# A change to a kernel

A Trainium2 kernel in Tile. Each change is traced through the code before it is run; then its result is given, and at the end why.

## The inputs

From the reference program:

~~~python
D_MODEL = 1024
BATCH = 1
SEQ = 256
DEPTH = 1
GRID_W = 64
N_MEM = 256
EPS = 1e-6
ATT_HEADS = 8
ATT_KV_HEADS = 2
ATT_HEAD_DIM = 64
ATT_WIDTH = ATT_HEADS * ATT_HEAD_DIM
KV_WIDTH = ATT_KV_HEADS * ATT_HEAD_DIM
ROPE_THETA = 10000.0
Q_BLOCK = 128
SGU_GROUPS = 4
SGU_WIDTH = 512
SGU_GROUP_CH = SGU_WIDTH // SGU_GROUPS
SGU_CHUNK = 128
IN_COLS = ATT_WIDTH + 2 * KV_WIDTH + 2 * SGU_WIDTH + 2 * D_MODEL
X_HEADS = 4
X_HEAD_DIM = 128
X_WIDTH = X_HEADS * X_HEAD_DIM
N_GROUPS = 4
EXPERTS_PER_GROUP = 4
N_EXPERTS = N_GROUPS * EXPERTS_PER_GROUP
TOP_K = 2
D_EXPERT = 512
DEPTH_2 = 2
N_MIXERS = 4
HEADS_PER_GROUP = 4
GROUP_WIDTH = D_MODEL // N_MIXERS
HD = GROUP_WIDTH // HEADS_PER_GROUP
MIX_WIDTH = N_MIXERS * GROUP_WIDTH
NSA_HEADS = HEADS_PER_GROUP
NSA_CMP_LEN = 32
NSA_CMP_STRIDE = 16
NSA_CMP_HIDDEN = 4 * HD
NSA_SEL_LEN = 64
NSA_TOPK = 16
NSA_WINDOW = 512
DIFF_HEADS = HEADS_PER_GROUP
DIFF_QK_DIM = HD // 2
DIFF_V_DIM = HD
GLA_HEADS = HEADS_PER_GROUP
HG_DK = HD
def setup_inputs(seed=0):
    out = dict(first_inputs(seed))
    for name, value in second_inputs(seed + 1).items():
        if name != "x":
            out[name + "_2"] = value
    return out
def setup_inputs(seed=0):
    import zlib
    import numpy as np
    out = dict(_drawn_inputs(seed))
    spreads = {}
    factors = {'nsa_qk_gain_2': 3.591,
     'diff_qk_gain_2': 3.562,
     'gla_norm_2': 2.947,
     'hgrn_norm_2': 3.634,
     'ple_norm_2': 19.249,
     'diff_lambda_2': 2.776,
     'diff_norm_2': 4.055}
    for name, (base, spread) in spreads.items():
        noise = np.random.default_rng([zlib.crc32(name.encode()), seed]).standard_normal(out[name].shape)
        drawn = base * np.exp(spread * noise) if base else spread * noise
        out[name] = __import__('jax').numpy.asarray(drawn.astype(out[name].dtype))
    for name, factor in factors.items():
        out[name] = (out[name] * factor).astype(out[name].dtype)
    return out
~~~

## The kernel

This version passes the check below. Parts that the changes do not touch are left out, as marked.

~~~python
import math
from contextlib import ExitStack, contextmanager
from functools import partial
from types import SimpleNamespace
import numpy as np
import concourse.bass as bass
import concourse.tile as tile
from concourse import mybir
from concourse._compat import with_exitstack
F32 = mybir.dt.float32
F32R = mybir.dt.float32r
BF16 = mybir.dt.bfloat16
# ... lines 13 to 19 left out
D = 1024
# ... lines 21 to 30 left out
def _constants():
# ... lines 32 to 44 left out
        same = (r[:, None] // (2 * lv)) == (r[None, :] // (2 * lv))
# ... lines 46 to 52 left out
    cc, ss = np.cos(ang), np.sin(ang)
    c["cos"] = np.repeat(cc, 2, 1).reshape(2, 128, 64).transpose(1, 0, 2).reshape(128, 128)
    sg = np.stack([-ss, ss], -1).reshape(S, 64)
# ... lines 56 to 92 left out
MIX1 = dict(t8=5, t4=8, early=("rows", "qk", "sq", "w_sT", "v", "k_z"))
MIX2 = dict(t8=3, g3=3, g2=2, f4=2, qn=1, early=("at", "g3", "ld", "zg", "zh", "gqt", "gkt", "gb", "pt"))
_QPERM = np.concatenate([np.arange(h * 64, h * 64 + 64) for p in range(4) for h in (p, p + 4)])
def _layout(i):
# ... lines 97 to 122 left out
    for l in range(2):
        off = np.cumsum([0] + _IN2)
        w = i["w_in_2"][l]
        (nq, kc, vc, ks, vs, kw, vw, ng, dq, dk, dv, gq, gk, gv, glr, gog, rq, rf, ri, rog) = (
            w[:, a0:a1] for a0, a1 in zip(off[:-1], off[1:]))
        a[f"w_in2_{l}"] = _cols(cat([rf, gq, gk, rq, nq, ks, kw, vs, vw, dq, dk, dv, gv, ri, gog, rog], 1), 256)
# ... lines 129 to 165 left out
class _Prog:
    def __init__(self, ctx, tc, io, dump):
# ... lines 168 to 191 left out
        self.ss = self.cp.tile([128, 2, 4], F32, name="ss_x")
        self.ss_n, self.gates = 0, []
# ... lines 194 to 201 left out
        self.junk = self.cp.tile([128, D], BF16, name="junk")
    @contextmanager
    def phase(self, name, hl, raw=0, early=(), **counts):
# ... lines 205 to 223 left out
    def t8(self, name, dt=F32):
        return self.sp.tile([128, 2048], dt, name=name, tag="t8", bufs=self.counts["t8"])
# ... lines 226 to 234 left out
        w = self.raws[self.turn_of % len(self.raws)].tile([128, 2048], F32, name="raw")
# ... lines 236 to 240 left out
            w = self.base.tile([128, 2048], F32, name="raw")
            self.nc.sync.dma_start(w[:, :ap.shape[1]], ap)
            self.ahead.append(w)
    def split(self, src):
# ... lines 245 to 252 left out
        if self.gates:
            self.behind((hi, lo), self.gates.pop(0))
# ... lines 255 to 259 left out
        tiles = [self.split(w[:, i * n:(i + 1) * n]) for i in range(2)]
        def at(k, c0=0, c1=cols):
# ... lines 262 to 264 left out
    def behind(self, ins, last):
        for i, to in zip(ins, last):
            if not to:
                continue
            self.tc.add_manual_dep(i.ins, to.ins.name, mybir.DependencyInfo(
                mybir.DependencyClass.NoSync, mybir.DependencyReason.DATA), reason="issue order")
# ... lines 271 to 281 left out
    def rsqrt(self, dst, src, mul, add, n, pool=False):
        nc = self.nc
        v = self.sp.tile([128, 64], F32, name="rs_v")
        nc.vector.tensor_scalar(v[:, :n], src, mul, add, op0=ALU.mult, op1=ALU.add)
# ... lines 286 to 296 left out
    def zero(self, t, to=0.0):
        self.behind((self.nc.gpsimd.memset(t, to),), (self.rs_ins,))
    def squares(self, c, n, ts=(0, 1)):
        w = D // n
        for t in ts:
            ins = self.nc.scalar.activation(self.junk[:, :w], self.x[:, t, c * w:(c + 1) * w], AF.Square,
                                            accum_out=self.ss[:, t, c:c + 1])
        self.ss_n = n
        return ins
    def scaled(self, x, ss):
        rs = self.sp.tile([128, 2], F32, name="rs")
        self.rsqrt(rs, ss, 1.0 / D, EPS, 2)
        return self.scale_by(x, rs)
    def scale_by(self, x, rs):
        nc = self.nc
        xs = self.t8("xs").rearrange("p (t d) -> p t d", t=2)
        for c in range(2):
            sl = slice(c * 512, (c + 1) * 512)
            for t in range(2):
                nc.vector.tensor_scalar(xs[:, t, sl], x[:, t, sl], rs[:, t:t + 1], None, op0=ALU.mult)
        return xs
    def sum_x(self):
# ... lines 319 to 321 left out
        ss = self.sp.tile([128, 2], F32, name="ss")
        self.nc.vector.tensor_reduce(ss, self.ss[:, :, :self.ss_n], axis=AX.X, op=ALU.add)
        return ss
    def rms_x(self):
        return self.scaled(self.x, self.sum_x())
    def rstd_x(self):
        rs = self.sp.tile([128, 2], F32, name="rs")
        self.rsqrt(rs, self.sum_x(), 1.0 / D, EPS, 2)
        return rs
    def rms_scale(self, x):
        ss = self.sp.tile([128, 2], F32, name="ss")
        for t in range(2):
            self.nc.scalar.activation(self.junk, x[:, t], AF.Square, accum_out=ss[:, t:t + 1])
        return self.scaled(x, ss)
# ... lines 336 to 341 left out
    def transposed(self, xs, gain, pool=None):
        nc = self.nc
        hi = self.t8("xth", F32R).rearrange("p (k t) -> p k t", k=8)
        lo = self.t8("xtl", F32R).rearrange("p (k t) -> p k t", k=8)
        pool = pool or self.psC
        for k2 in range(4):
            ps = self.bank(pool, "ps_tr").rearrange("p (k t) -> p k t", k=2)
            for k in range(2):
                for t in range(2):
                    nc.tensor.transpose(ps[:, k, t * 128:(t + 1) * 128],
                                        xs[:, t, (2 * k2 + k) * 128:(2 * k2 + k + 1) * 128], self.ident)
# ... lines 353 to 355 left out
        self.gates = [()] * 2 + [ins] * 8
        return hi, lo
    def half_out(self, w, ps, xt, g, i):
# ... lines 359 to 364 left out
        if i == 1:
            xs = self.x[:, :, g * 256:(g + 1) * 256]
            nc.vector.tensor_tensor(xs, xs, ps, op=ALU.add)
# ... lines 368 to 374 left out
    def attend(self, sc):
# ... lines 376 to 380 left out
        for t in range(2):
            nc.scalar.activation(pr[:, t], sc[:, t], AF.Exp, bias=mx[:, t:t + 1], accum_out=sm[:, t:t + 1])
        nc.vector.reciprocal(sm, sm)
        nc.scalar.mul(pr[:, 0], pr[:, 0], sm[:, 0:1])
# ... lines 385 to 389 left out
    def mixer1(self):
# ... lines 391 to 406 left out
        def mem_norm():
            mem = self.t8("mem").rearrange("p (t d) -> p t d", t=2)
# ... lines 409 to 466 left out
        def rotate():
            qk = v.qk
            ssq = self.sp.tile([128, 2, 10], F32, name="ssq")
            for t in range(2):
                sq = self.sp.tile([128, 10, 64], F32, name="sq")
                nc.scalar.activation(sq.rearrange("p h d -> p (h d)"), qk[:, t], AF.Square)
                nc.vector.tensor_reduce(ssq[:, t], sq, axis=AX.X, op=ALU.add)
            rq = self.sp.tile([128, 2, 10], F32, name="rq")
            self.rsqrt(rq.rearrange("p t h -> p (t h)"), ssq.rearrange("p t h -> p (t h)"), 1.0 / 64, EPS, 20, True)
            qk4 = qk.rearrange("p t (h d) -> p t h d", d=64)
            nc.vector.tensor_tensor(qk4, qk4, rq[:, :, :, None].to_broadcast([128, 2, 10, 64]), op=ALU.mult)
# ... lines 478 to 489 left out
        def turn_qk():
# ... lines 491 to 498 left out
            for p2 in range(2):
                ps = self.turned(lambda c, t: qk[:, t, (2 * p2 + c) * 128:(2 * p2 + c + 1) * 128], "ps_qt", self.psS)
                nc.scalar.mul(v.q_t[:, 2 * p2:2 * p2 + 2], ps, 0.125)
        def head(h):
# ... lines 503 to 513 left out
            for k in range(2):
                for i, a in enumerate((v.p_t, p_t)):
                    sl = slice(64 * i, 64 * i + 64)
                    nc.tensor.matmul(o[sl], v.v[:, k, sl], a[:, k], start=k == 0, stop=k == 1)
            self.split_evac(v.ot[0][:, p], v.ot[1][:, p], o)
        def unit_mix(g2):
# ... lines 520 to 533 left out
            sl = slice(2 * g2, 2 * g2 + 2)
            nc.vector.tensor_tensor(tmp, tmp, v.u_t[:, sl], op=ALU.mult)
            self.split_evac(v.st[0][:, sl], v.st[1][:, sl], tmp)
        def gate(g):
            if g == 0:
                v.gates = [self.t8("gates").rearrange("p (m a t) -> p m a t", m=4, a=2) for _ in range(2)]
            nc.scalar.activation(v.gates[g % 4 // 2][:, 2 * (g % 2):2 * (g % 2) + 2, g // 4], cols_of(v.xt, w_in[7 + g], "ps_g"),
                                 AF.Tanh, scale=0.5)
        def merge(mm):
            g, m = divmod(mm, 4)
            if mm == 0:
                v.mg = [self.t8("mg" + a, F32R).rearrange("p (k t) -> p k t", k=8) for a in "hl"]
# ... lines 546 to 551 left out
            nc.vector.scalar_tensor_tensor(tmp, v.gates[g][:, m], 1.0, ps, op0=ALU.add, op1=ALU.mult)
# ... lines 553 to 565 left out
        def cross_q(g):
# ... lines 567 to 569 left out
            nc.scalar.mul(v.q_t[:, 2 * g:2 * g + 2], cols_of(v.xt, io["w_cq"][g], "ps_cq"), 128 ** -0.5)
# ... lines 571 to 579 left out
        def cross_out(i):
# ... lines 581 to 583 left out
            for g in range(2):
                w = self.split(v.wc[g][:, i * 1024:(i + 1) * 1024])
                for t in range(2):
# ... lines 587 to 589 left out
                    if i == 1:
                        xs = self.x[:, t, g * 512:(g + 1) * 512]
                        nc.vector.tensor_tensor(xs, xs, v.pc[g][t], op=ALU.add)
# ... lines 593 to 663 left out
        before = self.c("before").bitcast(BF16)
# ... lines 665 to 670 left out
    def split_rows(self, rs):
# ... lines 672 to 674 left out
        for t in range(2):
            for c in range(2):
                sl = slice(c * 512, (c + 1) * 512)
                hi = nc.scalar.activation(h[:, t, sl], self.x[:, t, sl], AF.Copy, scale=rs[:, t:t + 1])
                if t + c == 0:
                    self.behind((hi,), self.xt_ins)
        def low(t, c, last=None):
            sl = slice(c * 512, (c + 1) * 512)
            ins = nc.vector.scalar_tensor_tensor(l[:, t, sl], self.x[:, t, sl], rs[:, t:t + 1], h[:, t, sl].bitcast(F32),
                                                 op0=ALU.mult, op1=ALU.subtract)
            self.behind((ins,), (last,))
            return ins
        return (h, l), low, hi
    def gate_splits(self, rows, low, ev):
        self.last_ev = ev[7]
        self.gates = [(rows, low), (rows, ev[0][1]), (rows, ev[2][1]), (ev[1][0], ev[4][1]), (ev[4][0], ev[6][1]), ev[7]]
# ... lines 691 to 694 left out
            nc.tensor.matmul(ps, self.c("before").bitcast(BF16)[:, 128:], mask[:, t], start=t == 0, stop=t == 1)
# ... lines 696 to 700 left out
    def overflow(self, flag, parts, gain, comb, rk, n, rows, nf, gu, down):
# ... lines 702 to 704 left out
        some = nc.values_load(flag[0:1, 0:1])
        raws, self.raws, ahead, self.ahead = self.raws, [r for r in self.raws if r is not self.base], self.ahead, []
        with tc.If(some > 0):
            idr = self.sp.tile([128, 128], F32R, name="idr", bufs=1)
            nc.vector.tensor_copy(idr, self.ident)
            xt = (self.t8("xo") if nf > 1 else self.sp.tile([128, 4096], F32, name="xo", tag="t16"))[:, :2048].rearrange("p (k t) -> p k t", k=8)
# ... lines 711 to 720 left out
            with tc.For_i(0, n, 1) as e:
# ... lines 722 to 724 left out
                for f in range(nf):
# ... lines 726 to 735 left out
                    ht = (self.t8("hto") if nf > 1 else self.sp.tile([128, 4096], F32, name="hto", tag="t16"))[:, :1024].rearrange("p (k t) -> p k t", k=4)
                    for m in range(2):
                        sl = slice(2 * m, 2 * m + 2)
                        nc.scalar.activation(ht[:, sl], acc[0][m], AF.Silu)
                        nc.vector.tensor_tensor(ht[:, sl], ht[:, sl], acc[1][m], op=ALU.mult)
# ... lines 741 to 757 left out
    def moe1(self):
        nc, io = self.nc, self.io
        gain = self.gcols[:, 3]
        rs = self.rstd_x()
        ps = self.logits(gain, self.w_r[0], 20, self.sp.tile([128, 4096], F32, name="x_t", tag="t16")[:, :2048])
        lg = self.small("lg", 2, 20)
        for t in range(2):
            nc.vector.scalar_tensor_tensor(lg[:, t], ps[:, t], rs[:, t:t + 1], self.b_r, op0=ALU.mult, op1=ALU.add)
        parts, low, rows = self.split_rows(rs)
# ... lines 767 to 774 left out
        for t in range(2):
            ins = nc.vector.scalar_tensor_tensor(groups(mask)[:, t], r[:, t, 1:], 1.5, selb[:, t], op0=ALU.is_lt, op1=ALU.mult)
# ... lines 777 to 791 left out
        def places(g):
            oh = self.sp.tile([128, 2, 4, 2, 64], F32R, name="oh")
            for t in range(2):
                ins = nc.vector.tensor_tensor(oh[:, t], self.c("slots")[:, None, None, :64].to_broadcast([128, 4, 2, 64]),
                                        rk[:, t, 4 * g:4 * g + 4, None, None].to_broadcast([128, 4, 2, 64]), op=ALU.is_equal)
                if g:
                    self.behind((ins,), self.last_ev[1:])
# ... lines 799 to 823 left out
                w = self.weights(io["w_gu1"][e, a, c], 4)
                for k in range(4):
                    for n in range(2):
                        nc.tensor.matmul(ps, xe[:, 4 * c + k, e % 4], w(k)[n], start=c + k + n == 0,
                                         stop=c == 1 and k == 3 and n == 1)
                self.fill()
            sb = self.sp.tile([128, 512], F32, name="gu_sb", bufs=3)
            nc.scalar.copy(sb, ps)
            st["gu", e, a] = sb
        def hidden(e):
            pt = self.bank(self.psB if e == 15 else self.psC, "ps_gt").rearrange("p (a f s) -> p a f s", a=2, f=4)
            for a in range(2):
                for f in range(4):
                    nc.tensor.matmul(pt[:, a, f], st["gu", e, a][:, f * 128:(f + 1) * 128], fold, start=True, stop=True)
            sg = self.sp.tile([128, 4, 64], F32, name="sg")
            nc.scalar.activation(sg, pt[:, 0], AF.Silu)
            nc.vector.tensor_tensor(sg, sg, pt[:, 1], op=ALU.mult)
            ht = self.sp.tile([128, 4, 2, 64], F32R, name="ht")
            nc.scalar.copy(ht[:, :, 0], sg)
            nc.vector.tensor_tensor(ht[:, :, 1], sg, ht[:, :, 0].bitcast(F32), op=ALU.subtract)
            st["ht", e] = ht
        def down(e):
            ht = st["ht", e]
            for c in range(2):
                w = self.weights(io["w_d1"][e, c], 4)
                ps = self.bank(self.psC, "ps_d")
                for k in range(4):
                    for n in range(2):
                        nc.tensor.matmul(ps, ht[:, k], w(k)[n], start=k + n == 0, stop=k == 3 and n == 1)
                if _whole(e):
                    o = [self.sp.tile([128, 512], F32, name="oe", bufs=4)]
                    nc.scalar.mul(o[0], ps, st["oht", e][1])
                else:
                    o = [self.sp.tile([128, 512], F32R, name="oe" + n, bufs=2) for n in "hl"]
                    self.split_evac(o[0], o[1], ps, st["oht", e][1])
                st["o", e, c] = o
        def scatter(e):
            for c in range(2):
                for t in range(2):
                    for n, o in enumerate(st["o", e, c]):
                        nc.tensor.matmul(y[2 * t + c], st["oht", e][0][:, t * 128:(t + 1) * 128], o,
                                         start=e + n == 0, stop=e == 15 and n + 1 == len(st["o", e, c]))
        self.gate_splits(rows, low(1, 1, places(0)), [gather(0, k) for k in range(8)])
        flag = self.overflow_flag(mask, 16, 64)
        def second(e):
            up(e, 1)
            self.side.append(partial(turn, e))
            if e == 15:
                self.fill(99)
            if e < 12:
                if e % 4 == 0:
                    places(e // 4 + 1)
                self.side += [partial(gather, e // 4 + 1, k) for k in range(8) if k // 3 == e % 4]
        def first(e):
            if e % 4 == 3:
                self.fill(99)
            up(e, 0)
        parts_of = {"u": first, "v": second, "h": hidden, "d": down, "s": scatter}
        for e in range(18):
            for n, lag in _TURN:
                if 0 <= e - lag < 16:
                    parts_of[n](e - lag)
        for t in range(2):
            for c in range(2):
                xs = self.x[:, t, c * 512:(c + 1) * 512]
                nc.vector.tensor_tensor(xs, xs, y[2 * t + c], op=ALU.add)
                self.squares(c, 2, (t,))
        w = io["w_in2_0"].rearrange("g p k c -> g p (k c)")
        self.load_ahead(io["g_final"].broadcast_to([128, D]), w[3], w[4], w[5])
        self.overflow(flag, parts, gain, comb, rk, 16, 64, 1,
                      lambda e, f, a, c: io["w_gu1"][bass.ds(e, 1), a, c].rearrange("o p k c -> (o p) (k c)"),
                      lambda e, f, c: io["w_d1"][bass.ds(e, 1), c].rearrange("o p k c -> (o p) (k c)"))
        self.dump("x3", self.x)
    def norm2(self, l, gain):
        nc = self.nc
        if not self.first_norm:
            return self.transposed(self.rms_x(), gain)
        self.first_norm = False
        nc, x = self.nc, self.x
        g = self.load(self.io["g_final"].broadcast_to([128, D]), D)
        ss = self.sum_x()
        rs, rq = (self.sp.tile([128, 2], F32, name="rs") for _ in range(2))
        self.rsqrt(rs, ss, 1.0 / D, EPS, 2)
        u = self.t8("u").rearrange("p (t d) -> p t d", t=2)
        for c in range(2):
            for t in range(2):
                sl = slice(c * 512, (c + 1) * 512)
                nc.vector.tensor_tensor(u[:, t, sl], x[:, t, sl], g[:, sl], op=ALU.mult)
                nc.scalar.activation(self.junk[:, :512], u[:, t, sl], AF.Square, accum_out=self.ss[:, t, c:c + 1])
        su = self.sp.tile([128, 2], F32, name="ss")
        nc.vector.tensor_reduce(su, self.ss[:, :, :2], axis=AX.X, op=ALU.add)
        nc.vector.tensor_tensor(rq, rs, rs, op=ALU.mult)
        nc.vector.tensor_tensor(su, su, rq, op=ALU.mult)
        self.rsqrt(rq, su, 1.0 / D, EPS, 2)
        nc.vector.tensor_tensor(rq, rq, rs, op=ALU.mult)
        xs = self.scale_by(u, rq)
        xt = self.transposed(xs, gain)
# ... lines 921 to 927 stand in the diff
        n = x.shape[2]
        r = self.sp.tile([128, 2, n // d], F32, name=name, bufs=1)
        for t in range(2):
            sq = self.sp.tile([128, 512], F32, name="hsq", tag="pr", bufs=3)
            nc.scalar.activation(sq[:, :n], x[:, t], AF.Square)
            nc.vector.tensor_reduce(r[:, t], sq[:, :n].rearrange("p (h d) -> p h d", d=d), axis=AX.X, op=ALU.add)
        f = r.rearrange("p t h -> p (t h)")
        self.rsqrt(f, f, 1.0 / d, EPS, 2 * n // d, pool)
        return r
    def mixer2(self, l):
        nc, io = self.nc, self.io
        one = lambda name, *shape: self.sp.tile([128, *shape], F32, name=name, bufs=1)
        rows = one("rows2", _R2W)
        nc.sync.dma_start(rows, io[f"rows2_{l}"].broadcast_to([128, _R2W]))
        row = lambda n: rows[:, _R2[n][0]:_R2[n][0] + _R2[n][1]]
        gc = one("gc", 6)
        nc.sync.dma_start(gc, io[f"gc_{l}"])
        gq = one("gq", 2)
        wg2 = self.sp.tile([16, 128], F32, name="wg2", bufs=1)
        nc.sync.dma_start(wg2, io[f"w_gate2_{l}"])
        cw2 = one("cw2", 2, 2, 64)
        nc.sync.dma_start(cw2, io[f"cmp_w2_{l}"])
        pos = one("pos", 2, 16)
        nc.sync.dma_start(pos, io[f"cmp_pos_{l}"])
        xt = self.norm2(l, self.gcols[:, 4 + 3 * l])
        for o, i, f in ((gq[:, 0:1], gc[:, 0:1], 0.125), (gq[:, 1:2], gc[:, 4:5], 32 ** -0.5), (cw2, cw2, 0.5)):
            self.behind((nc.gpsimd.tensor_scalar(o, i, f, None, op0=ALU.mult),), (self.rs_ins,))
        w_in = io[f"w_in2_{l}"]
        def rows_of(g, name):
            w = self.weights(w_in[g], 8)
            ps = self.bank(self.psD, name).rearrange("p (t c) -> p t c", t=2)
            for t in range(2):
                self.proj(ps[:, t], w, xt, t, 8)
            return ps
        def cols_of(g, name):
            w = self.weights(w_in[g], 8)
            ps = self.bank(self.psD, name).rearrange("p (m t) -> p m t", m=2)
            for m in range(2):
                self.proj_t(ps[:, m], w, m, xt, 8)
            return ps
        turned = partial(self.turned, pool=self.psS)
        lam_init = 0.8 - 0.6 * math.exp(-0.3 * l)
        v = SimpleNamespace()
        oall = self.t8("oall")
        o_s = oall[:, :512].rearrange("p (c t) -> p c t", c=2)
        v.od = oall[:, 512:1024].rearrange("p (c t) -> p c t", c=2)
        o_d = oall[:, 512:1024].rearrange("p (t c) -> p t c", t=2)
        v.lt = oall[:, 1024:].rearrange("p (c t) -> p c t", c=4)
        o_l = [oall[:, a:a + 512].rearrange("p (t c) -> p t c", t=2) for a in (1024, 1536)]
        def sparse_in():
            v.qn, v.vsw = self.tn("qn", "qn", [128, 2, 384]), one("vsw", 2, 128)
            nc.scalar.copy(v.qn[:, :, :256], rows_of(3, "ps_nq"))
            ps = rows_of(4, "ps_nk")
            nc.scalar.copy(v.qn[:, :, 256:], ps[:, :, :128])
            nc.scalar.copy(v.vsw, ps[:, :, 128:])
        def sparse_norm():
            qn = v.qn
            rq = self.head_rstd("rqn", qn, 64)
            q4 = qn.rearrange("p t (h d) -> p t h d", d=64)
            nc.vector.tensor_tensor(q4[:, :, :4], q4[:, :, :4], rq[:, :, :4, None].to_broadcast([128, 2, 4, 64]), op=ALU.mult)
            kk = self.tn("g2", "kk", [128, 2, 2, 2, 64])
            for t in range(2):
                sh = [128, 2, 2, 64]
                nc.vector.tensor_tensor(kk[:, t], q4[:, t, 4:6, None, :].to_broadcast(sh),
                                        rq[:, t, 4:6, None, None].to_broadcast(sh), op=ALU.mult)
            v.q_t, v.k_t = one("nq_t", 2, 256), one("nk_t", 2, 256)
            ps = turned(lambda c, t: qn[:, t, c * 128:(c + 1) * 128], "ps_nqt")
            nc.scalar.activation(v.q_t, ps, AF.Identity, scale=gq[:, 0:1])
            ps = turned(lambda c, t: kk[:, t, c].rearrange("p a d -> p (a d)"), "ps_nkt")
            for c in range(2):
                nc.scalar.activation(v.k_t[:, c], ps[:, c], AF.Identity, scale=gc[:, 1 + c:2 + c])
        def sparse(h):
            pt = self.sparse_head(v.q_t, v.k_t, v.ng, h)
            if h % 2 == 0:
                v.pt = pt
                return
            vs = [[v.vsw[:, :, b * 64:(b + 1) * 64]] * 2 for b in range(2)]
            nc.scalar.copy(o_s[:, h // 2], self.pair_out((v.pt, pt), vs))
        def diff_in(g):
            if g == 0:
# ... lines 1008 to 1045 left out
        def gates():
# ... lines 1047 to 1092 left out
        def linear_qk():
            v.qt, v.kt = one("gqt", 3, 256), one("gkt", 3, 256)
            ps = cols_of(1, "ps_gqk")
            nc.scalar.mul(v.qt[:, 2], ps[:, 0], 32 ** -0.5)
# ... lines 1097 to 1133 left out
        def normed(o, ps, rs):
            heads = lambda a: a.rearrange("p t (h d) -> p t h d", d=64)
            nc.vector.tensor_tensor(heads(o), heads(ps), rs[:, :, :, None].to_broadcast([128, 2, o.shape[2] // 64, 64]), op=ALU.mult)
# ... lines 1137 to 1147 left out
        def to_mix(c2):
            if not hasattr(v, "mix"):
                v.mix = [self.t8("mix", F32R).rearrange("p (k t) -> p k t", k=8) for _ in range(2)]
# ... lines 1151 to 1156 left out
            sl = slice(2 * c2, 2 * c2 + 2)
            self.split_evac(v.mix[0][:, sl], v.mix[1][:, sl], ps)
# ... lines 1159 to 1166 left out
        steps = dict(si=sparse_in, sn=sparse_norm, dn=diff_norm, dv=diff_v, nr=narrow, gi=gate_in, ga=gates, qk=linear_qk,
# ... lines 1168 to 1181 left out
    def linear_attention(self, qt, kt, b):
        nc = self.nc
        at = self.sp.tile([128, 8, 3, 128], F32, name="at", tag="at", bufs=1)
# ... lines 1185 to 1194 left out
        def fill_z(z, e, lv, first=False):
            sl = slice(0, lv) if first else slice(lv, 2 * lv)
            part = lambda a: a.rearrange("p c (n s) -> p c n s", s=2 * lv)[:, :, :, sl]
# ... lines 1198 to 1279 left out
    def compressed(self, l, k2, pos, cw2, gc, q_t, ng, out):
# ... lines 1281 to 1321 left out
        ss = self.sp.tile([128, 1], F32, name="kcs", bufs=1)
        self.zero(ss, 1.0)
        nc.scalar.activation(kc[:, 0], ps[:15, :64], AF.Square, accum_out=ss[:15])
        self.rsqrt(ss, ss, 1.0 / 64, EPS, 1)
        nc.vector.tensor_scalar(kc, ps[:15, None, :64].to_broadcast([15, 2, 64]), ss[:15], None, op0=ALU.mult)
# ... lines 1327 to 1374 left out
    def sparse_head(self, q_t, k_t, ng, h):
# ... lines 1376 to 1382 left out
        for t in range(2):
# ... lines 1384 to 1389 left out
            for br in range(2):
                nc.scalar.activation(pr[:, br, :w], sc[:, br], AF.Exp, bias=mx[:, t, br:br + 1], accum_out=sm[:, t, br:br + 1])
# ... lines 1392 to 1394 left out
        for t in range(2):
            p = [prs[t][:, br, :128 * (t + 1)] for br in range(2)]
            nc.scalar.mul(p[0], p[0], sm[:, t, 0:1])
# ... lines 1398 to 1404 left out
    def diff_head(self, l, q_t, k_t, lam):
# ... lines 1406 to 1416 left out
        def head(h):
# ... lines 1418 to 1420 left out
            for c in range(2):
# ... lines 1422 to 1430 left out
                for t in range(2):
                    sl = slice(t * 128, t * 128 + 128 * (t + 1))
                    m = mx[:, 2 * c + t:2 * c + t + 1]
                    nc.vector.tensor_reduce(m, sc[:, sl], axis=AX.X, op=ALU.max, negate=True)
                    nc.scalar.activation(pr[:, sl], sc[:, sl], AF.Exp, bias=m, accum_out=sm[:, 2 * c + t:2 * c + t + 1])
# ... lines 1436 to 1439 left out
            for c in range(2):
                p = prs[c]
                nc.scalar.mul(p[:, :128], p[:, :128], sm[:, 2 * c:2 * c + 1])
# ... lines 1443 to 1463 left out
    def ple(self, l, pp=None):
        nc, io = self.nc, self.io
        xs = self.rms_x()
        pp = pp or self.ple_rows(l)
        xt = self.transposed(xs, self.gcols[:, 6 + 3 * l])
        for g in range(4):
# ... lines 1470 to 1473 left out
            sl = slice(g * 256, (g + 1) * 256)
            th = self.sp.tile([128, 2, 256], F32, name="ple_th")
            nc.scalar.activation(th, ps, AF.Tanh, scale=0.5)
            nc.vector.scalar_tensor_tensor(th, th, 1.0, pp[:, :, sl], op0=ALU.add, op1=ALU.mult)
            nc.vector.scalar_tensor_tensor(self.x[:, :, sl], th, 0.5, self.x[:, :, sl], op0=ALU.mult, op1=ALU.add)
            if l == 0:
                self.squares(g, 4)
            else:
                nc.sync.dma_start(self.out[:, :, sl], self.x[:, :, sl])
        self.dump(f"h{l}c", self.x)
    def ffn(self):
        nc, io = self.nc, self.io
        xs = self.rms_x()
        pp = self.ple_rows(0)
        xt = self.transposed(xs, self.gcols[:, 5])
# ... lines 1489 to 1509 left out
        for t in range(2):
            for c in range(2):
                xs = self.x[:, t, c * 512:(c + 1) * 512]
                nc.vector.tensor_tensor(xs, xs, y[2 * t + c], op=ALU.add)
# ... lines 1514 to 1516 left out
    def moe2(self):
        nc, io = self.nc, self.io
        gain = self.gcols[:, 8]
        rs = self.rstd_x()
        ps = self.logits(gain, self.w_r[1], 8, self.t8("x_t"))
        lg = self.small("lg", 2, 8)
        nc.vector.tensor_tensor(lg, ps, rs[:, :, None].to_broadcast([128, 2, 8]), op=ALU.mult)
        parts, low, rows = self.split_rows(rs)
# ... lines 1525 to 1531 left out
        def places(g):
            oh = self.sp.tile([128, 2, 2, 128], F32R, name="oh")
            ins = nc.vector.tensor_tensor(oh, self.c("slots")[:, None, None, :].to_broadcast([128, 2, 2, 128]),
                                    rk[:, :, 2 * g:2 * g + 2, None].to_broadcast([128, 2, 2, 128]), op=ALU.is_equal)
            if g:
                self.behind((ins,), self.last_ev[1:])
            st["oh", g] = oh
            st["xe", g] = [self.t8("xe" + n, F32R).rearrange("p (k s) -> p k s", k=8) for n in "hl"]
# ... lines 1540 to 1617 left out
        self.gates = [(), st["last"], st["last"]]
# ... lines 1619 to 1625 left out
def tile_two_blocks(ctx, tc, io, out, dump=None, start=None):
# ... lines 1627 to 1633 left out
    def layer0():
# ... lines 1635 to 1637 left out
        with p.phase("ffn", 4, t8=3):
            p.ple(0, p.ffn())
    def layer1():
        with p.phase("mix2_1", 0, **MIX2):
            p.mixer2(1)
        with p.phase("moe2", 0, raw=6, t8=4):
            p.moe2()
        with p.phase("ple1", 2, t8=3):
# ... lines 1646 to 1666 left out
~~~

## The check

Each version is built for the chip and then run in the instruction-level simulator with its race detector on. The run must end, and the outputs must be finite and agree with the reference within bounds. A version can fail by a data race, a semaphore race, a deadlock, NaN or inf, wrong values, a read of memory that it has not written, or a refusal by the build. The simulator fills memory that was never written with NaN and refuses most reads of bytes that still belong to an earlier tile. Tile gives a tile its slot at its first write; tiles of one tag take their slots in the order in which the code first writes them, while other ready work may be reordered; a deadlock over slots is found when the kernel is built.

## Change 1, to the kernel above

~~~diff
--- before.py
+++ after.py
@@ -921,7 +921,7 @@
         for c in range(2):
             for t in range(2):
                 sl = slice(c * 512, (c + 1) * 512)
-                nc.scalar.mul(x[:, t, sl], u[:, t, sl], rs[:, t:t + 1])
+                self.behind((nc.scalar.mul(x[:, t, sl], u[:, t, sl], rs[:, t:t + 1]),), self.gates[-1])
         return xt
     def head_rstd(self, name, x, d, pool=True):
         nc = self.nc
~~~

### Trace

1. The diff has one hunk, in the `c`, `t` loop at the end of the first-layer branch of `norm2`. Each of four `nc.scalar.mul(x[:, t, sl], u[:, t, sl], rs[:, t:t + 1])` now goes through `behind` with `self.gates[-1]`. It touches `u` (tag `t8`), `self.x`, `rs` and the list `self.gates`. No shape, bank or operand changes.

2. Does `self.gates[-1]` hold something usable? `transposed` ends with `self.gates = [()] * 2 + [ins] * 8`, ten entries, the last being `ins`. `split` hands one entry to `behind((hi, lo), self.gates.pop(0))`, so an entry is a pair, high part then low part. Nothing pops between `xt = self.transposed(xs, gain)` and the loop. Indexing does not pop, so later users of the list see the same ten entries. This closes as legal.

3. What edge results? `zip` of a one-element tuple with the pair gives (mul, first of pair). The mul is ordered after the high-part evacuation of the last bank, `k2 = 3`. The lines assigning `ins` are left out, but the assignment to `gates` stands after the `k2` loop, so `ins` is the last trip's. All four muls get this edge.

4. Are data orderings weakened? The edge is only added. The reads of `x` by the `u` products and the write by the mul keep their tracked dependency. `rs` is read at mul time, and the two `rs` tiles were written earlier. No race or stale value arises.

5. Who now waits for the muls? They are the last readers of `u`. Tiles of tag `t8` in this branch, in first-write order: `u`, `xs` (in `scale_by`), `xth`, `xtl`. `MIX2` sets `t8=3`, and `t8` takes `bufs=self.counts["t8"]`. The layer 0 phase line is left out; `layer1` uses `**MIX2` for the same mixer, and three is the printed count. The `g` row uses `self.load`, whose printed tiles are raw tiles rather than `t8`.

6. Slots by hand: `u` takes slot 0, `xs` slot 1, `xth` slot 2. `xtl` is first written by the low evacuation of `k2 = 0` and needs a released slot. Candidates: slot 0, free after the `u` readers (products, squares, `scale_by`, the four muls); slot 1, free after all sixteen transposes reading `xs`. `xth` is still in use.

7. Before the change, the muls needed only `u`, `x` and `rs`, so they could run beside the transposes and free slot 0 for `xtl`. With the edge, slot 0 is freed only after the high evacuation of `k2 = 3`.

8. Can slot 1 be freed instead? Each trip takes one bank from `psC`, `ps_tr`: two 256-column blocks of fp32, 2 KiB, one whole bank. The Trainium skill's PSUM page gives 8 banks per partition. First trip, `k2 = 0`: four transposes fill a bank; the high evacuation may run into `xth`, while the low one waits for `xtl`'s slot, so the bank stays held. Trips 1 and 2 hold theirs likewise. The last trip, `k2 = 3`, needs a fourth bank unless a low evacuation releases one.

9. How many banks has `psC`? Its creation is left out. The printed names are `psS`, `psB`, `psC` and `psD`, and `moe1` keeps four accumulators `y` live beside its `psC` and `psB` tiles. That leaves at most three for `psC` if `psB` is disjoint from it and from `y`. With two or three, trip 3 cannot get a bank.

10. The circle closes: low evacuation 0 waits for a slot for `xtl`; slot 0 waits for the muls; the muls wait for high evacuation 3; that waits for the transposes of `k2 = 3`; those wait for a bank that low evacuation 0 (or 1, 2) must release. Slot 1 waits for the same transposes. No reordering breaks it, since every member is a dependency or a resource, and tiles of one tag take their slots in the order in which the code first writes them.

11. Could the later `oall` tile of tag `t8` help? It is first written after `xtl`, so it stands behind in the slot order and releases nothing. The other layer's call returns early through `self.transposed(self.rms_x(), gain)` with only `xs`, `xth`, `xtl`, three tiles for three slots, and is untouched.

12. Weighing: no value, race or legality fault appears. The new edge ties the release of `u` to the end of a stage whose second output needs that slot. The forecast is a slot deadlock found while building, contingent on three `t8` slots and fewer than four `psC` banks, as the printed lines suggest.

Verdict before the run: it deadlocks (chance of passing: 14 in 100).

### Result

The version deadlocked.

~~~text
DeadlockException: Deadlock detected!
Tile raw_5967 (needed by I-5968, InstDMACopy from kernel.py::237) is waiting for a slot of tag 'raw' (without tag= or offset=, a tile's tag is its name) of pool 'raw' (bufs=4); all of that tag's slots are held by raw_5350, raw_5352, raw_5846, raw_5907.
Tile ps_tr_5613 (needed by I-5614, InstMatmult from kernel.py::351) is waiting for a slot of tag 'ps4' of pool 'ps4' (bufs=1); all of that tag's slots are held by ps_tr_5595.
Tile ps_tr_5622 (needed by I-5623, InstMatmult from kernel.py::351) is waiting for a slot of tag 'ps3' of pool 'ps3' (bufs=1); all of that tag's slots are held by ps_tr_5604.
Tile xtl_5594 (needed by I-5601, InstTensorScalarPtr from kernel.py::341) is waiting for a slot of tag 't8' of pool 'mix2_0' (bufs=3); all of that tag's slots are held by u_5571, xs_5588, xth_5593.
If the tiles on a line above must be live at the same time, raise bufs= for their tag or give some of them another tag.
  line 1663, in kernel: with _tile.TileContext(nc, schedule_with_timeline_sim=True) as tc:
~~~

## Trying a fix

Steps 7 to 10 found it: `xtl_5594` waits while `u_5571`, `xs_5588` and `xth_5593` hold `t8`; `ps_tr_5595` and `ps_tr_5604` hold `ps4` and `ps3`. The repair must take `u` out of `t8`. Tag `at`, used later and larger, can hold it.

~~~diff
--- before.py
+++ after.py
@@ -905,5 +905,5 @@
         rs, rq = (self.sp.tile([128, 2], F32, name="rs") for _ in range(2))
         self.rsqrt(rs, ss, 1.0 / D, EPS, 2)
-        u = self.t8("u").rearrange("p (t d) -> p t d", t=2)
+        u = self.sp.tile([128, 2048], F32, name="u", tag="at", bufs=1).rearrange("p (t d) -> p t d", t=2)
         for c in range(2):
             for t in range(2):
~~~

`xs`, `xth` and `xtl` now fill the three `t8` slots, so the low evacuations free both banks and the multiplications may follow the last high one. `u` needs 8 KiB per partition; the `at` tile of `linear_attention` already needs 12 KiB, so the total should stand. Its first write comes later and waits for `u`. The risk is in left-out lines: how `early` places tag `at`, or another user of it. A pass is likely. Chance of passing: 86 in 100.

The patched version passed the check.

The pass confirms that the build finds an order with `u` in tag `at`, and that the space and values hold; the patched version was not run on a chip. The patch cures the fault and keeps all four muls behind `self.gates[-1]`. It adds a wait: the first write of `at` in `linear_attention` now also comes after those muls. The try said that the repair must take `u` out of `t8`, which is too strict: the message also names a higher `bufs=` for the tag, and a fourth `t8` slot would break the same circle if the space allows it. How `early` places the tag stays unseen.

## Why change 1 failed

A slot frees only after every access of its tile, as the message and the stated slot behaviour show, and an order edge on the last reader delays that release as much as a data dependency would. Before the change the muls had no edge to the evacuations. They needed only `u`, `x` and `rs`, so `u` could release its slot while the transposes were still under way.

On a chip. The build stops while the instructions are being ordered, so no program exists and nothing reaches a chip.

The trace in hindsight. Step 10 decided it, with steps 6 and 7 behind it. Three details are wrong. Step 6 lists the products among the readers of `u`, but they read `x` and `g` and write `u`; the slot's release is the same. Step 8 says "Trips 1 and 2 hold theirs likewise", but trip 2's `ps_tr_5613` is itself waiting for `ps4`, so the shortage begins at the third bank and not the fourth. Step 10 lets low evacuation "(or 1, 2)" release a bank, but trip 2 has none. Step 5 took `t8=3` for layer 0 from `layer1`, and step 9 bounded `psC` by a guess about left-out pool lines; the message settles both with `bufs=3` and the two single-slot tags. Step 3's choice of the last high evacuation rests on left-out lines. The patched version keeps that edge and passes once `u` holds no `t8` slot.

To carry over. When an ordering edge delays the last reader of a pooled tile until a later stage ends, count that tag's slots and the PSUM banks, and check whether that stage's own outputs need the slot being held.
